# Reordering of the start-up phase: first loads, first modulation products, first RMS norm and the scaling pipeline of layer 0

A Trainium2 kernel in raw Bass, reviewed for correctness before it was run.

## The reference

~~~python
import jax, jax.numpy as jnp
from jax import lax
import numpy as np
D_MODEL = 1024
BATCH = 1
SEQ = 256
DEPTH = 2
GRID_W = 64
CTX_LEN = 256
HEAD_DIM = 64
A_HEADS = 8
A_KV_HEADS = 2
A_GROUP = A_HEADS // A_KV_HEADS
B_HEADS = 4
C_GROUPS = 4
C_GROUP_DIM = 64
C_WIDTH = C_GROUPS * C_GROUP_DIM
POOL_WINDOWS = (2, 4, 8, 16)
NA_WIN_ROWS = 8
NA_WIN_COLS = 16
Q_BLOCK = 128
ROPE_THETA = 10000.0
AXIS_ROPE_DIM = HEAD_DIM // 2
N_BRANCHES = 3
D_FF = 2816
N_EXPERTS = 8
TOP_K = 2
D_FF_EXPERT = 3584
N_DENSE_LAYERS = (DEPTH + 1) // 2
N_MOE_LAYERS = DEPTH // 2
EPS = 1e-6
A_Q = A_HEADS * HEAD_DIM
A_KV = A_KV_HEADS * HEAD_DIM
B_W = B_HEADS * HEAD_DIM
IN_SPLITS = (A_Q, A_KV, A_KV, B_W, B_W, B_W, C_WIDTH, N_BRANCHES * D_MODEL)
IN_COLS = sum(IN_SPLITS)
kernel_name = "hybrid_parallel_gqa_natten_pool_moe_diffusion"
def rms_norm(x, g):
    xf = x.astype(jnp.float32)
    y = xf * lax.rsqrt(jnp.mean(xf * xf, axis=-1, keepdims=True) + EPS)
    return (y * g.astype(jnp.float32)).astype(x.dtype)
def modulate(h, shift, scale):
    return h * (1 + scale) + shift
def axial_rope_tables(n_tok):
    t = jnp.arange(n_tok, dtype=jnp.int32)
    pos = jnp.stack([t // GRID_W, t % GRID_W], axis=-1).astype(jnp.float32)
    inv_freq = ROPE_THETA ** (-jnp.arange(0, AXIS_ROPE_DIM, 2, dtype=jnp.float32) / AXIS_ROPE_DIM)
    ang = pos[:, :, None] * inv_freq[None, None, :]
    return jnp.cos(ang), jnp.sin(ang)
def apply_axial_rope(x, cos, sin):
    B, S, H, _ = x.shape
    xr = x.reshape(B, S, H, 2, 2, AXIS_ROPE_DIM // 2).astype(jnp.float32)
    x1, x2 = xr[..., 0, :], xr[..., 1, :]
    cs = cos[None, :, None]
    sn = sin[None, :, None]
    out = jnp.stack([x1 * cs - x2 * sn, x2 * cs + x1 * sn], axis=-2)
    return out.reshape(x.shape).astype(x.dtype)
def gqa_core(q, k, v):
    s = jnp.einsum('bqkgd,bnkd->bkgqn', q, k).astype(jnp.float32) * (HEAD_DIM ** -0.5)
    p = jax.nn.softmax(s, axis=-1).astype(v.dtype)
    return jnp.einsum('bkgqn,bnkd->bqkgd', p, v)
def gqa_axial_attention(q_x, k_x, v_x, q_c, k_c, v_c, cos, sin):
    B, S = q_x.shape[:2]
    q_x = apply_axial_rope(q_x, cos, sin)
    k_x = apply_axial_rope(k_x, cos, sin)
    k_all = jnp.concatenate([k_c, k_x], axis=1)
    v_all = jnp.concatenate([v_c, v_x], axis=1)
    qb = q_x.reshape(B, S // Q_BLOCK, Q_BLOCK, A_KV_HEADS, A_GROUP, HEAD_DIM).transpose(1, 0, 2, 3, 4, 5)
    o = lax.map(lambda qblk: gqa_core(qblk, k_all, v_all), qb)
    o_x = o.transpose(1, 0, 2, 3, 4, 5).reshape(B, S, A_Q)
    o_c = None
    if q_c is not None:
        L = q_c.shape[1]
        o_c = gqa_core(q_c.reshape(B, L, A_KV_HEADS, A_GROUP, HEAD_DIM), k_c, v_c).reshape(B, L, A_Q)
    return o_x, o_c
def neighbourhood_attention(q_x, k_x, v_x, q_c, k_c, v_c, rel_bias):
    B, S = q_x.shape[:2]
    rows = S // GRID_W
    wr = min(NA_WIN_ROWS, rows)
    n_win = wr * NA_WIN_COLS
    qg = q_x.reshape(B, rows, GRID_W, B_HEADS, HEAD_DIM)
    kg = k_x.reshape(B, rows, GRID_W, B_HEADS, HEAD_DIM)
    vg = v_x.reshape(B, rows, GRID_W, B_HEADS, HEAD_DIM)
    col = np.arange(GRID_W)
    col_start = np.clip(col - NA_WIN_COLS // 2, 0, GRID_W - NA_WIN_COLS)
    col_idx = col_start[:, None] + np.arange(NA_WIN_COLS)[None, :]
    dc_idx = col_idx - col[:, None] + (NA_WIN_COLS - 1)
    bias_c = rel_bias[:, :, dc_idx]
    scale = HEAD_DIM ** -0.5
    def one_row(r):
        rs = jnp.clip(r - wr // 2, 0, rows - wr)
        k_rows = lax.dynamic_slice_in_dim(kg, rs, wr, axis=1)
        v_rows = lax.dynamic_slice_in_dim(vg, rs, wr, axis=1)
        k_win = k_rows[:, :, col_idx]
        v_win = v_rows[:, :, col_idx]
        q_row = lax.dynamic_index_in_dim(qg, r, axis=1, keepdims=False)
        dr_idx = rs + jnp.arange(wr) - r + (NA_WIN_ROWS - 1)
        bias = jnp.take(bias_c, dr_idx, axis=1).transpose(0, 2, 1, 3)
        s_win = jnp.einsum('bjhd,brjchd->bhjrc', q_row, k_win).astype(jnp.float32) * scale
        s_win = (s_win + bias[None].astype(jnp.float32)).reshape(B, B_HEADS, GRID_W, n_win)
        s_ctx = jnp.einsum('bjhd,blhd->bhjl', q_row, k_c).astype(jnp.float32) * scale
        p = jax.nn.softmax(jnp.concatenate([s_win, s_ctx], axis=-1), axis=-1).astype(v_x.dtype)
        p_win = p[..., :n_win].reshape(B, B_HEADS, GRID_W, wr, NA_WIN_COLS)
        p_ctx = p[..., n_win:]
        o = jnp.einsum('bhjrc,brjchd->bjhd', p_win, v_win) + jnp.einsum('bhjl,blhd->bjhd', p_ctx, v_c)
        return o.reshape(B, GRID_W, B_W)
    o = lax.map(one_row, jnp.arange(rows))
    o_x = o.transpose(1, 0, 2, 3).reshape(B, S, B_W)
    o_c = None
    if q_c is not None:
        L = q_c.shape[1]
        o_c = gqa_core(q_c[:, :, :, None, :], k_c, v_c).reshape(B, L, B_W)
    return o_x, o_c
def pool_mixer(u, w, scale):
    B, N, _ = u.shape
    ug = u.reshape(B, N, C_GROUPS, C_GROUP_DIM)
    csum = jnp.cumsum(ug.astype(jnp.float32), axis=1)
    csum = jnp.concatenate([jnp.zeros((B, 1, C_GROUPS, C_GROUP_DIM), jnp.float32), csum], axis=1)
    t = np.arange(N)[:, None]
    win = np.array(POOL_WINDOWS)[None, :]
    lo = np.clip(t - win // 2, 0, N)
    hi = np.clip(t - win // 2 + win, 0, N)
    g = np.arange(C_GROUPS)[None, :]
    cnt = (hi - lo).astype(np.float32)[None, :, :, None]
    mean = (csum[:, hi, g] - csum[:, lo, g]) / cnt
    d = (mean - ug.astype(jnp.float32)).astype(u.dtype)
    y = jnp.einsum('bngc,gcd->bngd', d, w)
    return y.reshape(B, N, C_WIDTH) * scale
def branch_merge(y_a, y_b, y_c, gates, w_pa, w_pb, w_pc, w_out):
    g_a, g_b, g_c = jnp.split(gates, N_BRANCHES, axis=-1)
    m = (jax.nn.sigmoid(g_a) * (y_a @ w_pa) + jax.nn.sigmoid(g_b) * (y_b @ w_pb)
         + jax.nn.sigmoid(g_c) * (y_c @ w_pc))
    return m @ w_out
def token_mixers(px, pc, q_g, k_g, rel_bias, pool_w, pool_scale, w_pa, w_pb, w_pc, w_out, cos, sin, want_ctx):
    offs = np.cumsum(IN_SPLITS)[:-1].tolist()
    aq, ak, av, bq, bk, bv, cu, gates = jnp.split(px, offs, axis=-1)
    caq, cak, cav, cbq, cbk, cbv, ccu, cgates = jnp.split(pc, offs, axis=-1)
    def heads(t, h):
        return t.reshape(t.shape[0], t.shape[1], h, HEAD_DIM)
    qa = rms_norm(heads(aq, A_HEADS), q_g)
    ka = rms_norm(heads(ak, A_KV_HEADS), k_g)
    cka = rms_norm(heads(cak, A_KV_HEADS), k_g)
    cqa = rms_norm(heads(caq, A_HEADS), q_g) if want_ctx else None
    y_a, cy_a = gqa_axial_attention(qa, ka, heads(av, A_KV_HEADS), cqa, cka, heads(cav, A_KV_HEADS), cos, sin)
    cqb = heads(cbq, B_HEADS) if want_ctx else None
    y_b, cy_b = neighbourhood_attention(heads(bq, B_HEADS), heads(bk, B_HEADS), heads(bv, B_HEADS),
                                        cqb, heads(cbk, B_HEADS), heads(cbv, B_HEADS), rel_bias)
    y_c = pool_mixer(cu, pool_w, pool_scale)
    out_x = branch_merge(y_a, y_b, y_c, gates, w_pa, w_pb, w_pc, w_out)
    out_c = None
    if want_ctx:
        cy_c = pool_mixer(ccu, pool_w, pool_scale)
        out_c = branch_merge(cy_a, cy_b, cy_c, cgates, w_pa, w_pb, w_pc, w_out)
    return out_x, out_c
def swiglu(h, w1, w3, w2):
    return (jax.nn.silu(h @ w1) * (h @ w3)) @ w2
def moe_swiglu(h, router_w, router_b, w1, w3, w2):
    logits = (h @ router_w).astype(jnp.float32) + router_b.astype(jnp.float32)
    top_val, top_idx = lax.top_k(logits, TOP_K)
    top_p = jax.nn.softmax(top_val, axis=-1)
    combine = jnp.sum(jax.nn.one_hot(top_idx, N_EXPERTS, dtype=jnp.float32) * top_p[..., None], axis=-2)
    out = jnp.zeros_like(h)
    for e in range(N_EXPERTS):
        out = out + combine[..., e:e + 1].astype(h.dtype) * swiglu(h, w1[e], w3[e], w2[e])
    return out
def setup_inputs(seed: int = 0) -> dict:
    key = jax.random.key(seed)
    ks = jax.random.split(key, 32)
    f32 = jnp.float32
    D = D_MODEL
    def nrm(k, shape, scale):
        return jax.random.normal(k, shape, f32) * scale
    return {
        "x": nrm(ks[0], (BATCH, SEQ, D), 1.0),
        "c": nrm(ks[1], (BATCH, D), 1.0),
        "ctx": nrm(ks[2], (BATCH, CTX_LEN, D), 1.0),
        "c_ctx": nrm(ks[3], (D,), 1.0),
        "w_mod": nrm(ks[4], (DEPTH, D, 6 * D), 0.5 * D ** -0.5),
        "b_mod": nrm(ks[5], (DEPTH, 6 * D), 0.02),
        "norm1_g": 1.0 + nrm(ks[6], (DEPTH, D), 0.02),
        "norm2_g": 1.0 + nrm(ks[7], (DEPTH, D), 0.02),
        "w_in": nrm(ks[8], (DEPTH, D, IN_COLS), D ** -0.5),
        "q_norm_g": 1.0 + nrm(ks[9], (DEPTH, HEAD_DIM), 0.02),
        "k_norm_g": 1.0 + nrm(ks[10], (DEPTH, HEAD_DIM), 0.02),
        "na_rel_bias": nrm(ks[11], (DEPTH, B_HEADS, 2 * NA_WIN_ROWS - 1, 2 * NA_WIN_COLS - 1), 0.5),
        "pool_w": nrm(ks[12], (DEPTH, C_GROUPS, C_GROUP_DIM, C_GROUP_DIM), C_GROUP_DIM ** -0.5),
        "pool_scale": 1.0 + nrm(ks[13], (DEPTH, C_WIDTH), 0.1),
        "w_branch_a": nrm(ks[14], (DEPTH, A_Q, D), A_Q ** -0.5),
        "w_branch_b": nrm(ks[15], (DEPTH, B_W, D), B_W ** -0.5),
        "w_branch_c": nrm(ks[16], (DEPTH, C_WIDTH, D), C_WIDTH ** -0.5),
        "w_out": nrm(ks[17], (DEPTH, D, D), D ** -0.5),
        "ffn_w1": nrm(ks[18], (N_DENSE_LAYERS, D, D_FF), D ** -0.5),
        "ffn_w3": nrm(ks[19], (N_DENSE_LAYERS, D, D_FF), D ** -0.5),
        "ffn_w2": nrm(ks[20], (N_DENSE_LAYERS, D_FF, D), D_FF ** -0.5),
        "router_w": nrm(ks[21], (N_MOE_LAYERS, D, N_EXPERTS), D ** -0.5),
        "router_b": nrm(ks[22], (N_MOE_LAYERS, N_EXPERTS), 0.01),
        "moe_w1": nrm(ks[23], (N_MOE_LAYERS, N_EXPERTS, D, D_FF_EXPERT), D ** -0.5),
        "moe_w3": nrm(ks[24], (N_MOE_LAYERS, N_EXPERTS, D, D_FF_EXPERT), D ** -0.5),
        "moe_w2": nrm(ks[25], (N_MOE_LAYERS, N_EXPERTS, D_FF_EXPERT, D), D_FF_EXPERT ** -0.5),
        "final_g": 1.0 + nrm(ks[26], (D,), 0.02),
    }
def reference(x, c, ctx, c_ctx, w_mod, b_mod, norm1_g, norm2_g, w_in, q_norm_g, k_norm_g, na_rel_bias,
              pool_w, pool_scale, w_branch_a, w_branch_b, w_branch_c, w_out, ffn_w1, ffn_w3, ffn_w2,
              router_w, router_b, moe_w1, moe_w3, moe_w2, final_g):
    S = x.shape[1]
    L = ctx.shape[1]
    cos, sin = axial_rope_tables(S)
    xc = ctx
    silu_c = jax.nn.silu(c)
    silu_cc = jax.nn.silu(c_ctx)
    for layer in range(DEPTH):
        want_ctx = layer < DEPTH - 1
        mod = silu_c @ w_mod[layer] + b_mod[layer]
        cmod = silu_cc @ w_mod[layer] + b_mod[layer]
        sh1, sc1, g1, sh2, sc2, g2 = jnp.split(mod[:, None, :], 6, axis=-1)
        csh1, csc1, cg1, csh2, csc2, cg2 = jnp.split(cmod, 6, axis=-1)
        hx = modulate(rms_norm(x, norm1_g[layer]), sh1, sc1)
        hc = modulate(rms_norm(xc, norm1_g[layer]), csh1, csc1)
        mx, mc = token_mixers(hx @ w_in[layer], hc @ w_in[layer], q_norm_g[layer], k_norm_g[layer],
                              na_rel_bias[layer], pool_w[layer], pool_scale[layer], w_branch_a[layer],
                              w_branch_b[layer], w_branch_c[layer], w_out[layer], cos, sin, want_ctx)
        x = x + g1 * mx
        hx = modulate(rms_norm(x, norm2_g[layer]), sh2, sc2)
        if want_ctx:
            xc = xc + cg1 * mc
            hc = modulate(rms_norm(xc, norm2_g[layer]), csh2, csc2)
            h_all = jnp.concatenate([hc, hx], axis=1)
        else:
            h_all = hx
        if layer % 2 == 0:
            i = layer // 2
            f = swiglu(h_all, ffn_w1[i], ffn_w3[i], ffn_w2[i])
        else:
            i = layer // 2
            f = moe_swiglu(h_all, router_w[i], router_b[i], moe_w1[i], moe_w3[i], moe_w2[i])
        if want_ctx:
            xc = xc + cg2 * f[:, :L]
            fx = f[:, L:]
        else:
            fx = f
        x = x + g2 * fx
    return rms_norm(x, final_g)
_drawn_inputs = setup_inputs
def setup_inputs(seed=0):
    import zlib
    import numpy as np
    out = dict(_drawn_inputs(seed))
    spreads = {}
    factors = {'norm1_g': 7.039,
     'norm2_g': 3.814,
     'q_norm_g': 8.0,
     'k_norm_g': 8.0,
     'na_rel_bias': 5.724,
     'router_b': 4.63,
     'final_g': 2.79}
    for name, (base, spread) in spreads.items():
        noise = np.random.default_rng([zlib.crc32(name.encode()), seed]).standard_normal(out[name].shape)
        drawn = base * np.exp(spread * noise) if base else spread * noise
        out[name] = __import__('jax').numpy.asarray(drawn.astype(out[name].dtype))
    for name, factor in factors.items():
        out[name] = (out[name] * factor).astype(out[name].dtype)
    return out
~~~

## The kernel before

This version passed the check below.

Parts that the change does not touch are left out, as marked.

~~~python
from contextlib import ExitStack
import numpy as np
import concourse.bass as bass
from concourse import mybir
F32 = mybir.dt.float32
F32R = mybir.dt.float32r
I32 = mybir.dt.int32
ALU = mybir.AluOpType
ACT = mybir.ActivationFunctionType
AX = mybir.AxisListType.X
P = 128
D = 1024
DC = D // P
S = 256
T = 2 * S
CTX, LAT = 0, 1
DEPTH = 2
HD = 64
GRID_W = 64
KEY_TILES = T // P
F_DENSE = 2816
FC = F_DENSE // P
PART_CHUNKS = (8, 8, 6)
N_EXPERTS = 8
F_EXPERT = 3584
GROUPS = F_EXPERT // 512
SLOTS = 96
PASSES = -(-S // SLOTS)
EPS = 1e-6
SLAB = 2048
RING = 3
MOE_RING = 16
OVER_RING = 14
BANKS = 5
MASKED = -1e30
CONST_COLS = {}
# ... lines 37 to 42 left out
N_CONST = _at
N_FIRST_CONST = CONST_COLS["perm"][0]
VEC_COLS = {}
# ... lines 46 to 53 left out
N_VEC = _at
W_IN_Q = (0, 1)
W_IN_KV, W_IN_BQ, W_IN_BK, W_IN_BV, W_IN_U, W_IN_GATE = 2, 3, 4, 5, 6, 7
MOD_PAIRS = 24
MOD_AT_START = range(4)
START_PAIRS = (0, 2, 1, 3)
# ... lines 60 to 68 left out
MOD_FIRST = 4
# ... lines 70 to 75 left out
OUT_OF_RING = [mod_beside(0, _s) for _s in range(len(attention_steps(0))) if _s % 3 == 1 and mod_beside(0, _s)]
MOD_GROUPS = 5
ROW_SLABS = [(part, i) for part in range(MOD_GROUPS, 12) for i in range(4)]
ROW_STREAMS = [2 if part <= 7 else 1 for part, _ in ROW_SLABS]
def row_sums(r):
    return 2 * sum(ROW_STREAMS[:r])
ROW_LOADS = {4: 3, 7: 1, 9: 1, 11: 1, 13: 1, 14: 1, 15: 1, 16: 1, 17: 1, 19: 1, 21: 1, 23: 1, 25: 2, 26: 2, 27: 2,
             28: 2, 29: 1, 30: 3, 32: 2}
assert sum(ROW_LOADS.values()) == len(ROW_SLABS)
LAST_BLOCKS = {(0, 2): [("out", 0, _j, _m) for _j in (2, 3) for _m in range(2)],
               (1, 1): [("down", 2, _j, _m) for _j in (2, 3) for _m in range(2)]}
IN_ORDER = [(0, 1, 2, 3, 4, 5, 6), (W_IN_BK, W_IN_KV, 0, 1, W_IN_BQ, W_IN_BV, W_IN_U)]
def is_split(slab):
    return slab[0] != "mod"
def schedule():
    slabs, fills = [], []
    def mod(i):
        if i not in MOD_AT_START and i not in OUT_OF_RING:
            slabs.extend([("mod", 2 * i), ("mod", 2 * i + 1)])
        if i % 2 == 0:
            fills.append(("mod", i // 2))
    def turned_mod(g):
        fills.append(("turned_mod", g))
    def norm(key):
# ... lines 100 to 194 left out
SLABS, FILLS = schedule()
SPLITS = {k: n for n, k in enumerate(k for k in SLABS if is_split(k))}
OWN_PLACE = {("w1", 0, 0): 2, ("in", 1, W_IN_BK): 3, ("w3", 0, 0): 4, ("in", 1, W_IN_KV): 4}
IN_TURN = [k for k in SPLITS if k not in OWN_PLACE]
SPLIT_PLACE = {**{k: n % 2 for n, k in enumerate(IN_TURN)}, **OWN_PLACE}
# ... lines 200 to 203 left out
SHARED = [("in", 0, 0), ("in", 0, 1), ("out", 0, 3), ("w2", 2, 3)]
# ... lines 205 to 225 left out
EXPERT_SLABS = []
# ... lines 227 to 231 left out
EXPERT_AT = {k: n for n, k in enumerate(EXPERT_SLABS)}
N_EXPERT_SLABS = len(EXPERT_SLABS)
ROUNDS = N_EXPERT_SLABS // OVER_RING
assert ROUNDS * OVER_RING == N_EXPERT_SLABS
STREAM_ROUNDS = N_EXPERTS * N_EXPERT_SLABS // MOE_RING
assert STREAM_ROUNDS * MOE_RING == N_EXPERTS * N_EXPERT_SLABS
STEPS = N_EXPERTS * GROUPS
STREAM = []
# ... lines 240 to 244 left out
STREAM_AT = {k: n for n, k in enumerate(STREAM)}
assert len(STREAM) == N_EXPERTS * N_EXPERT_SLABS
SCATTER_AT, GATHER_AT = 2, 5
PHASES = DC // 2
HALF_PHASES = PHASES // 2
RANK_AT = (0, 5, 1, 2, 6, 3, 4, 7)
WIDE = 5
SLOTS_AT = [SLOTS if rank < WIDE else 64 for rank in RANK_AT]
assert PASSES * SLOTS >= S + SLOTS - min(SLOTS_AT)
GATHERS = ((0,), (1, 2), (4, 3), (5, 6), (7,))
PLACE_AT = (0, 1, 2, 1, 0, 1, 2, 0)
GATHER_OF = {e: n for n, experts in enumerate(GATHERS) for e in experts}
GATHERED_BEFORE = N_EXPERTS - len(GATHERS)
# ... lines 258 to 262 left out
def build(nc, a):
    with ExitStack() as ctx:
# ... lines 265 to 267 left out
        def sem(name):
            return ctx.enter_context(nc.semaphore(name))
        def psum(name, shape):
            return ctx.enter_context(nc.psum_tensor(name, shape, F32))
# ... lines 272 to 277 left out
        Y = at("Y", 56, [P, DC, T])
        Y_LO = at("Y_LO", 56, [P, DC, T], F32R)
        Y_HI = at("Y_HI", 168, [P, DC, T], F32R)
        BK = at("BK", 72, [P, 2, T])
        V = at("V", 76, [P, KEY_TILES, 384])
        U = at("U", 82, [P, KEY_TILES, 256])
        BQ = at("BQ", 86, [P, 2, T])
        QK = at("QK", 90, [P, 5, T])
        M = at("M", 164, [P, 2, T])
        M_HI = at("M_HI", 72, [P, DC, T], F32R)
        M_LO = at("M_LO", 148, [P, DC, T], F32R)
        GATE = at("GATE", 88, [P, 6, T])
        HID_HI = at("HID_HI", 56, [P, 8, T], F32R)
        HID_LO = at("HID_LO", 72, [P, 8, T], F32R)
        HID = at("HID", 88, [P, 4, T])
        SILU = at("SILU", 96, [P, 2, T])
        H_LO = at("H_LO", 100, [P, DC, T], F32R)
        XT = at("XT", 116, [P, DC, T])
        H_HI = at("H_HI", 132, [P, DC, T], F32R)
        BIAS = at("BIAS", 148, [P, 2, 4, S])
        POOL = at("POOL", 156, [P, 2, 4, S])
        PR = at("PR", 164, [P, 2, 2, T])
        PT = at("PT", 172, [P, 4, 4, S])
        QK_SQ = at("QK_SQ", 164, [P, 4, T])
        Q_SUMS = at("Q_SUMS", 172, [P, T])
        K_TOK = at("K_TOK", 184, [P, KEY_TILES, P])
        K_TOK_SQ = at("K_TOK_SQ", 186, [P, KEY_TILES, P])
        SQ_SUM, SQ = ({k: at(f"{n}{k[0]}{k[1]}", kb_ if k in ((0, 2), (1, 1)) else late if k == (1, 2) else kb, [P, T])
                       for k in ((0, 1), (0, 2), (1, 1), (1, 2))}
                      for n, kb, kb_, late in (("SQ_SUM", 176, 96, 168), ("SQ", 180, 98, 170)))
        TMP = at("TMP", 184, [P, 2, T])
        DT = at("DT", 164, [P, 2, T])
        H_FIRST = at("H_FIRST", 168, [P, 4, T])
        H_NEW = at("H_NEW", 88, [P, 4, T])
        PW = at("PW", 188, [P, 2, P])
        LOGITS = at("LOGITS", 184, [P, S])
        COND_ROW = at("COND_ROW", 164, [P, 2, D])
        row_slab = [at(f"row_slab{i}", kb, [P, 2, D]) for i, kb in enumerate((172, 180, 148))]
        CONST = at("CONST", 189, [P, N_CONST])
        VEC = at("VEC", 195, [P, N_VEC])
# ... lines 318 to 330 left out
        HTOK_HI = at("HTOK_HI", 152, [P, 2, D], F32R)
        HTOK_LO = at("HTOK_LO", 116, [P, DC, T], F32R)
        HE = at("HE", 132, [P, 3, DC, SLOTS])
        SE = at("SE", 160, [P, 2, 384])
        GT = at("GT", 163, [P, 2, 384])
        GE = at("GE", 166, [P, 2, 3, P])
        YTOK_HI = at("YTOK_HI", 112, [SLOTS, D], F32R)
        YTOK_LO = at("YTOK_LO", 169, [SLOTS, D], F32R)
        YLAST = at("YLAST", 182.5, [SLOTS, 256])
        YMOVED = at("YMOVED", 182.5, [64, 512])
        SLOT_W = at("SLOT_W", 184.75, [SLOTS, 2])
        ONEHOT = at("ONEHOT", 181, [P, 2, 2, SLOTS], F32R)
        WEIGHTED = at("WEIGHTED", 188, [P, 2, SLOTS])
        SCATTER = at("SCATTER", 187, [SLOTS, S], F32R)
        R1 = at("R1", 183, [P, 2, 8])
        CMP = at("CMP", 183.25, [P, 2, 8, 8])
# ... lines 347 to 349 left out
        W, POS = (at(n, 150 + i / 8, [P, 2, N_EXPERTS + 1]) for i, n in enumerate(("W", "POS")))
        PERM, MIXED = at("PERM", 185, [P, 8, 8]), at("MIXED", 185.25, [P, 2, 8, 8])
        KEY, PLACED, ORDERF, COUNT_AT = (at(n, 186 + i / 16, [P, 8]) for i, n in enumerate(
            ("KEY", "PLACED", "ORDERF", "COUNT_AT")))
        ORDER = at("ORDER", 186.25, [P, 8], I32)
        W_AT, POS_AT, POS_OVER = (at(n, 186.5 + i / 8, [P, 2, N_EXPERTS + 1]) for i, n in enumerate(
            ("W_AT", "POS_AT", "POS_OVER")))
        RM, RSUM, RINV = (at(n, 150.5 + i / 8, [P, 2]) for i, n in enumerate(("RM", "RSUM", "RINV")))
        COUNT = at("COUNT", 151, [P, 8], I32)
        COUNTF = at("COUNTF", 151.125, [P, 8])
        MAXF = at("MAXF", 151.25, [P, 1])
        MAXI = at("MAXI", 151.375, [P, 1], I32)
        OUT = at("OUT", 132, [P, DC, S])
        SQF = at("SQF", 0, [P, DC, S])
        RMSF, RINVF = at("RMSF", 8, [P, S]), at("RINVF", 9, [P, S])
        def const(name, p0=0, p1=P):
            lo, hi = CONST_COLS[name]
            return CONST[p0:p1, lo:hi]
        def vec(name):
            lo, hi = VEC_COLS[name]
            return VEC[:, lo:hi]
        ident, ones, eps = const("ident"), const("ones"), const("eps")
        MOD = [small["mod0"], small["mod1"]]
        def mod_vec(layer, part, chunk, stream):
            col = (part * DC + chunk) * 2 + (1 - stream)
            return MOD[layer][:, col:col + 1]
        bank = [psum(f"bank{i}", [P, 512]) for i in range(BANKS)]
        turned_pair = psum("turned_pair", [P, 1024])
        turned = [turned_pair[:, 512 * i:512 * i + 512] for i in range(2)]
        pv_bank = psum("pv_bank", [P, 512])
        sq_bank = [turned[1], pv_bank]
        bcast_bank = [turned[0], pv_bank]
        consts_in, vecs_in, x_in = sem("consts_in"), sem("vecs_in"), sem("x_in")
        rest_of_consts_in, scale_half = sem("rest_of_consts_in"), sem("scale_half")
        pool_in = [sem(f"pool_in{l}") for l in range(DEPTH)]
# ... lines 385 to 400 left out
        L = range(DEPTH)
# ... lines 402 to 443 left out
        def acc(key):
            return bank[FILLS[key] % BANKS]
        def wait_full(eng, key):
            n = FILLS[key]
# ... lines 448 to 451 left out
        def wait_mod(eng, i):
            if i % 2:
                wait_full(eng, ("mod", i // 2))
            else:
                eng.wait_ge(first_pair_made, i // 2 + 1)
# ... lines 457 to 473 left out
        LOW_BY_DVE = (0, 3, 4)
        LOW_BY_POOL = (1, 2, 5, 6, 7)
# ... lines 476 to 497 left out
        def wait_slab_used(eng, k, i):
            eng.wait_ge(slab_used, i * N_EXPERT_SLABS + k + 1)
        up = [bank[0], bank[1]]
        down = [bank[2], bank[3]]
        gath = [bank[4], turned[0]]
        wt_bank = pv_bank
        last_gath = gath + [up[1], turned[1]]
# ... lines 505 to 507 left out
        LAST_CHUNKS = (6, 7)
# ... lines 509 to 527 left out
        def _(sp):
            def slab_source(key):
                kind = key[0]
                if kind == "mod":
                    return a["w_mod"][key[1]]
                if kind == "in":
# ... lines 534 to 563 left out
                    sp.dma_start(side_slab[2 * (n % 2) + m][:].rearrange("p k n -> p (k n)"), a["w_mod"][2 * i + m])\
                        .then_inc(side_in[n % 2], 16)
            ffn_at = SLABS["w1", 0, 0]
            row_at = iter(range(len(ROW_SLABS)))
            def row_loads(n):
                if n == 4:
                    wait_full(sp, ("w3", 0, 0, 1, LAT))
                    sp.dma_start(COND_ROW[:].rearrange("p a n -> p (a n)"), a["cond_row"]).then_inc(cond_row_in, 16)
                for _ in range(ROW_LOADS.get(n, 0)):
                    r = next(row_at)
                    if r >= 3:
                        sp.wait_ge(rows_made, row_sums(r - 2))
                    sp.dma_start(row_slab[r % 3][:].rearrange("p a n -> p (a n)"), a["w_mod_rows"][r])\
                        .then_inc(row_in[r % 3], 16)
            sp.dma_start(VEC[:], a["vecs"]).then_inc(vecs_in, 16)
            start_mod(0)
            sp.dma_start(XT[:].rearrange("p k n -> p (k n)"), a["xt"]).then_inc(x_in, 16)
            sp.dma_start(CONST[:, 0:N_FIRST_CONST], a["consts"][:, 0:N_FIRST_CONST]).then_inc(consts_in, 16)
            start_mod(1)
            load_slab(0, order[0])
            start_mod(2)
            load_slab(1, order[1])
            start_mod(3)
            for n in range(2, len(order)):
                if n == RING:
                    sp.dma_start(CONST[:, N_FIRST_CONST:N_CONST], a["consts"][:, N_FIRST_CONST:N_CONST])\
                        .then_inc(rest_of_consts_in, 16)
                if order[n] == ("in", 1, W_IN_BV):
                    wait_full(sp, last_fill(("in", 1, W_IN_BK)))
                    sp.dma_start(POOL[:].rearrange("p a g n -> p (a g n)"), a["pool_mat"]).then_inc(pool_in[1], 16)
                    sp.dma_start(BIAS[:].rearrange("p a h n -> p (a h n)"), a["rel_bias"][1]).then_inc(bias_in[1], 16)
                load_slab(n, order[n])
                if n >= ffn_at:
                    row_loads(n - ffn_at)
                if order[n][0] == "mod" and order[n][1] % 2 == 0:
                    i = order[n][1] // 2
                    if i == MOD_FIRST + 2:
# ... lines 601 to 723 left out
        def _(pe):
            def fill(key):
                n = FILLS[key]
                if n >= BANKS:
                    pe.wait_ge(free[n % BANKS], n // BANKS)
                return bank[n % BANKS]
            def filled(ins, key):
                ins.then_inc(full[FILLS[key] % BANKS], 1)
# ... lines 732 to 752 left out
            def chain(out, pairs):
# ... lines 754 to 756 left out
                return ins
            def mod(i):
                key, second = ("mod", i // 2), i % 2
                out = acc(key) if second else fill(key)
                if i in MOD_AT_START:
# ... lines 762 to 767 left out
                else:
                    w = [slab(("mod", 2 * i + n))[0] for n in range(2)]
                for k in range(DC):
                    at = 34 * k + 2 - 2 * second
# ... lines 772 to 777 left out
                else:
                    ins.then_inc(first_pair_made, 1)
            def turned_mod(g):
                out = fill(("turned_mod", g))
                wait_taken(pe, ("mod", g))
                for m in range(2):
                    row = 256 * (g % 2) + P * m
                    ins = mm(out[:, 8 * m:8 * m + 8], small["modrow"][:, row:row + P], const("fold"),
                             start=True, stop=True)
                filled(ins, ("turned_mod", g))
            def beside(out, n, cols=512):
                for _ in range(n):
                    mm(out[:, 0:cols], ident, CONST[:, 0:cols], start=True, stop=True)
            BESIDE_GATHER = 2
            def first_norm():
                key, tiles = (0, 1), T // P
                out = fill(("stat", key))
                pe.wait_ge(consts_in, 16)
                pe.wait_ge(sq_summed[key], DC - 1)
                for t in range(tiles):
                    ins = mm(out[:, t:t + 1], SQ_SUM[key][:, P * t:P * t + P], ones[:, 0:1], start=True, stop=True)
                filled(ins, ("stat", key))
                turned_mod(0)
                out = turned[0]
                pe.wait_ge(rrms_ready[key], 1)
                for t in range(tiles):
                    ins = mm(out[:, P * t:P * t + P], small["rrms"][:, t:t + 1].to_broadcast([P, P]), ident,
                             start=True, stop=True)
                ins.then_inc(bcast_ready[key], 1)
            def stream_stat(key, s):
                out = fill(("stat", key, s))
                pe.wait_ge(sq_summed[key], DC - 1 + 4 * s)
                for t in range(2):
                    ins = mm(out[:, t:t + 1], SQ_SUM[key][:, S * s + P * t:S * s + P * t + P], ones[:, 0:1], start=True,
                             stop=True)
                filled(ins, ("stat", key, s))
            def stream_bcast(key, s):
                pe.wait_ge(rrms_ready[key], s + 1)
# ... lines 816 to 845 left out
            def second_in_proj():
                ALL = slice(None)
# ... lines 848 to 883 left out
            def first_in_proj():
                layer = 0
                lo, hi = x_range(layer)
                ALL = slice(None)
# ... lines 888 to 903 left out
                def query_step(q, k):
# ... lines 905 to 907 left out
                    if k == DC - 1:
                        filled(ins, ("in", 0, ("q", q)))
                mod(2)
                for q in range(2):
                    outs[q] = fill(("in", 0, ("q", q)))
                pe.wait_ge(lo_pool, SPLITS[keys[0]] + 1)
                for k in range(4):
                    wait_first_h_low(pe, k)
                    for q in range(2):
                        query_step(q, k)
                mod(3)
                pe.wait_ge(lo_pool, SPLITS[keys[1]] + 1)
                outs[2] = fill(("in", 0, ("q", 2)))
                for k in range(4):
                    query_step(2, k)
                    if k == 1:
                        turned_mod(1)
                outs[3] = fill(("in", 0, ("q", 3)))
                for k in range(4):
# ... lines 927 to 991 left out
            def attention(layer):
# ... lines 993 to 1051 left out
                if layer == 0:
                    mod(mod_beside(layer, 0))
                else:
                    router_bias()
                for n in range(len(steps)):
                    if n + 2 < len(steps):
                        scores(n + 2)
                    if n and mod_beside(layer, n) is not None:
                        mod(mod_beside(layer, n))
                    if turned_beside(layer, n) is not None:
                        turned_mod(turned_beside(layer, n))
# ... lines 1063 to 1085 left out
            BRANCH_CHUNKS = (range(0, 4), range(4, 6), range(6, 8))
# ... lines 1087 to 1196 left out
            def route():
                logits = fill(("logit",))
                pe.wait_ge(router_ready, 1)
                def logit(k):
                    q = k % 4
                    wait_taken(pe, ("out", 1, k // 2, k % 2))
                    return mm(logits[32 * q:32 * q + 32, 0:S], small["router"][:, 32 * k:32 * k + 32], XT[:, k, S:T],
                              start=k < 4, stop=k >= 4)
                for k in range(DC - 1):
# ... lines 1206 to 1221 left out
                for i in range(4):
                    half, t = divmod(i, 2)
                    out = fill(("turn", i)) if i < 3 else turned[1]
                    for c in range(4):
                        ins = nc.tensor.transpose(out[:, P * c:P * c + P],
                                                  XT[:, 4 * half + c, S + P * t:S + P * t + P], ident)
                    if i < 3:
                        filled(ins, ("turn", i))
# ... lines 1230 to 1312 left out
            def stream():
# ... lines 1314 to 1352 left out
                for i in range(2):
                    down_slab(STEPS - 1, i, slab_of(("down", STEPS - 1, i)), STEPS, groups_at(N_EXPERTS - 1))
                beside(up[0], 1)
                for n in range(4):
                    if n == 3:
                        beside(up[0], 1)
                    scatter(N_EXPERTS - 1, n)
            def expert(e, i, again):
# ... lines 1361 to 1375 left out
                        up_slab(half, slab_of(("up", g, half)), 0, rows)
                    for half in range(2, 4):
                        up_slab(half, slab_of(("up", g, half)), 0, rows)
                    if g:
                        for half in range(2):
                            down_slab(g - 1, half, slab_of(("down", g - 1, half)), i * GROUPS + g)
                for half in range(2):
                    down_slab(GROUPS - 1, half, slab_of(("down", GROUPS - 1, half)), i * GROUPS + GROUPS)
                pe.wait_ge(scatter_ready, i + 1)
                wait_tokens_out(i, 3)
                for n in range(4):
                    if n >= 2:
                        pe.wait_ge(x_added, i * 4 + n - 1)
                    scatter_quarter(n, gath[n % 2])
                pe.wait_ge(x_added, i * 4 + 4)
            pe.wait_ge(cond_ready, 1)
            mod(0)
            mod(1)
            first_norm()
            for layer in L:
                if layer:
                    second_in_proj()
                else:
                    first_in_proj()
                attention(layer)
                pooling(layer)
                merge(layer)
                out_proj(layer)
                if layer == 0:
                    feed_forward()
            route()
            beside(pv_bank, BESIDE_GATHER)
            pe.wait_ge(onehot_ready, 1)
            for j in range(PHASES):
# ... lines 1410 to 1428 left out
        def _(act):
# ... lines 1430 to 1449 left out
            def squares(key, lo, hi, chunks, src_ready):
                if chunks[0] == 0 and key != (0, 1):
                    af(small["sqrt"][:], eps, ACT.Sqrt)
                for c in chunks:
                    src_ready(c)
                    if c >= 2:
                        act.wait_ge(sq_summed[key], max(1, c - 2))
                    af((sq_bank[c % 2] if 0 < c < DC - (key != (0, 1)) else SQ[key])[:, 0:hi - lo], XT[:, c, lo:hi], ACT.Square).then_inc(sq_ready[key], 1)
            def row_roots(key, tiles):
                wait_full(act, ("stat", key))
                af(small["rms"][:, 0:tiles], acc(("stat", key))[:, 0:tiles], ACT.Sqrt, scale=1.0 / D, bias=eps)\
                    .then_inc(freed(("stat", key)), 1)
            def first_norm():
                key = (0, 1)
                af(small["sqrt"][:], eps, ACT.Sqrt)
                high_part()
                row_roots(key, T // P)
                scale = small["scale1"]
                act.wait_ge(scale_half, 1)
                for c in range(DC):
                    if c == DC // 2:
                        act.wait_ge(scale_ready, 1)
                    act.wait_ge(tmp_ready[key], c + 1)
                    if c >= 4:
                        wait_first_h_low(act, c - 4)
                    af(H_FIRST[:, c % 4, S:T], TMP[:, c % 2, S:T], ACT.Identity, scale=scale[:, 2 * c:2 * c + 1],
                       bias=mod_vec(0, 0, c, LAT)).then_inc(h_ready, 1)
                    act.wait_ge(h_ready, c + 1)
                    act.wait_ge(h_ctx_ready, c + 1)
                    af(H_HI[:, c, :], H_FIRST[:, c % 4, :], ACT.Copy).then_inc(h_hi_ready[key], 1)
                    if c == 3:
                        high_part()
            def norm_by_stream(key, after, names, between):
                layer, w = key
                part = 0 if w == 1 else 3
                def square(c, s):
                    i = LAST_BLOCKS[key].index(names[c])
                    wait_taken(act, LAST_BLOCKS[key][i] + (s,))
                    act.wait_ge(sq_summed[key], c - 2 + 4 * s)
                    af(sq_bank[c % 2][:, 0:S], XT[:, c, stream_cols(s)], ACT.Square).then_inc(sq_ready[key], 1)
                def root(s):
                    wait_full(act, ("stat", key, s))
# ... lines 1492 to 1800 left out
            af(small["cond"][:].rearrange("p (k n) -> p k n", n=34)[:, :, 2:4],
               vec("cond").rearrange("p (k n) -> p k n", n=2), ACT.Silu).then_inc(cond_ready, 1)
            squares((0, 1), 0, T, range(DC), lambda c: act.wait_ge(x_in, 16))
            act.wait_ge(consts_in, 16)
            for layer in L:
                if layer:
                    second_in_proj()
                else:
                    first_norm()
                    first_in_proj()
                attention(layer)
# ... lines 1812 to 1833 left out
                else:
# ... lines 1835 to 1838 left out
                    af(LOGITS[:], acc(("logit",))[:, 0:S], ACT.Copy).then_inc(freed(("logit",)), 1)
                    row_roots((1, 2), 2)
            assert next(hi_of, None) is None
            act.wait_ge(rrms_ready[1, 2], 1)
# ... lines 1843 to 1862 left out
            def final(again):
                for c in range(DC):
                    act.wait_ge(x_added, 4 * N_EXPERTS * PASSES if again else 4 * (N_EXPERTS - 1) + c // 2 + 1)
                    af(SQF[:, c, :], XT[:, c, S:T], ACT.Square).then_inc(sqf_ready, 1)
                lo = VEC_COLS["final"][0]
                act.wait_ge(stat_ready, again + 1)
                af(RMSF[:], up[0][:, 0:S], ACT.Sqrt, scale=1.0 / D, bias=eps).then_inc(final_rms, 1)
                for c in LAST_CHUNKS:
                    af(OUT[:, c, :], XT[:, c, S:T], ACT.Copy, scale=VEC[:, lo + c:lo + c + 1]).then_inc(final_rms, 1)
            af(RMSF[:, 0:1], eps, ACT.Sqrt)
            final(0)
# ... lines 1874 to 1876 left out
        def _(dve):
            v = nc.vector
            seq = [0]
            def link(ins):
                seq[0] += 1
                ins.then_inc(dve_seq, 1)
                dve.wait_ge(dve_seq, seq[0])
            def mod(i):
                if i % 2 == 0:
                    return
                key, row = ("mod", i // 2), 256 * (i // 2 % 2)
                wait_full(dve, key)
                v.tensor_copy(small["modrow"][:, row:row + 256], acc(key)[:, 0:256]).then_inc(freed(key), 1)
            def turned_mod(g):
                key = ("turned_mod", g)
                wait_full(dve, key)
                layer, part = divmod(g, 6)
# ... lines 1894 to 1901 left out
                ins.then_inc(freed(key), 1)
            def first_scale(g):
                wait_taken(dve, ("turned_mod", g))
                lo = VEC_COLS["g1", 0][0] + 4 * g
                gain = VEC[:, lo:lo + 4].unsqueeze(2).to_broadcast([P, 4, 2])
# ... lines 1907 to 1911 left out
            def scale(layer, w):
                part = 1 if w == 1 else 4
                if 6 * layer + part < MOD_GROUPS:
                    wait_taken(dve, ("turned_mod", 6 * layer + part))
                else:
                    dve.wait_ge(row_parts_made, 2 if w == 1 else 3)
# ... lines 1918 to 1928 left out
                g = VEC[:, VEC_COLS["rw"][0]:VEC_COLS["rw"][1]].rearrange("p (k e) -> p k e", k=DC)
                scales = small["scale2"][:].rearrange("p (k s) -> p k s", s=2)[:, :, 0:1]
                dve.wait_ge(scale_ready, 4)
                v.tensor_tensor(small["router"][:].rearrange("p (k r e) -> p k r e", k=DC, r=4),
                                g.unsqueeze(2).to_broadcast([P, DC, 4, N_EXPERTS]),
                                scales.unsqueeze(3).to_broadcast([P, DC, 4, N_EXPERTS]), ALU.mult)\
                    .then_inc(router_ready, 1)
            def router_bias():
                key = ("router_bias",)
                wait_full(dve, key)
                v.tensor_tensor(small["router_bias"][:], acc(key)[:, 0:N_EXPERTS], vec("rb"), ALU.add)\
                    .then_inc(freed(key), 1)
            def first_norm():
                key, layer, w = (0, 1), 0, 1
                row_rrms(key, T // P)
                turned_mod(0)
                first_scale(0)
                mod(2)
                dve.wait_ge(bcast_ready[key], 1)
                def scaled(c):
                    if c >= 2:
                        dve.wait_ge(h_ready, c - 1)
                        dve.wait_ge(h_ctx_ready, c - 1)
                    v.tensor_tensor(TMP[:, c % 2, :], XT[:, c, :], turned[0][:], ALU.mult).then_inc(tmp_ready[key], 1)
                def h_ctx(c):
                    dve.wait_ge(tmp_ready[key], c + 1)
                    if c >= 4:
                        wait_first_h_low(dve, c - 4)
                    scale = small["scale1"]
                    v.tensor_scalar(H_FIRST[:, c % 4, 0:S], TMP[:, c % 2, 0:S], scale[:, 2 * c + 1:2 * c + 2],
                                    mod_vec(0, 0, c, CTX), ALU.mult, ALU.add)\
                        .then_inc(h_ctx_ready, 1)
                def h_low(c):
                    dve.wait_ge(h_hi_ready[key], c + 1)
                    v.tensor_tensor(H_LO[:, c, :], H_FIRST[:, c % 4, :], H_HI[:, c, :].bitcast(F32),
                                    ALU.subtract).then_inc(h_lo_dve[key], 1)
                first, second, n = ("in", 0, 0), ("in", 0, 1), slab_size(("in", 0, 0))
                scaled(0)
                for c in range(DC):
                    h_ctx(c)
                    if c < 4:
                        scaled(c + 1)
                    elif c + 2 < DC:
                        scaled(c + 2)
                    if c in LOW_BY_DVE:
                        h_low(c)
                    if c == 3:
                        scaled(5)
                        low_part(dve, v, first, n - dve_cols(first), n, lo_dve)
                        mod(3)
                        low_part(dve, v, second, n - dve_cols(second), n, lo_dve)
                        turned_mod(1)
                        first_scale(1)
            def sum_squares(key, lo, hi, c):
                dve.wait_ge(sq_ready[key], c + 1)
                n = hi - lo
# ... lines 1985 to 1996 left out
            def half_residual(part, name, c, s):
                key = name + (s,)
                wait_full(dve, key)
                x = XT[:, c, stream_cols(s)]
                v.scalar_tensor_tensor(x, acc(key)[:, 0:S], mod_vec(0, part, c, s), x, ALU.mult, ALU.add)\
                    .then_inc(freed(key), 1)
# ... lines 2003 to 2007 left out
            def residuals_by_stream(part, names, key, shared):
                layer, w = key
                scales = small["scale1" if w == 1 else "scale2"]
                def root(s):
                    wait_taken(dve, ("stat", key, s))
                    v.reciprocal(small["rrms"][:, 2 * s:2 * s + 2], small["rms"][:, 2 * s:2 * s + 2])\
                        .then_inc(rrms_ready[key], 1)
                def scaled(c, s):
                    wait_taken(dve, names[c] if c < 4 else names[c] + (s,))
                    dve.wait_ge(bcast_ready[key], s + 1)
                    if c >= 4:
                        wait_h_low(dve, key, c - 4, s)
                    v.scalar_tensor_tensor(H_NEW[:, c % 4, stream_cols(s)], XT[:, c, stream_cols(s)],
                                           scales[:, 2 * c + 1 - s:2 * c + 2 - s], bcast_bank[s][:, 0:S],
                                           ALU.mult, ALU.mult).then_inc(tmp_ready[key], 1)
# ... lines 2023 to 2046 left out
                for c in range(3):
                    scaled(c, CTX)
                low(0, CTX)
                scaled(3, CTX)
                low(1, CTX)
                half_residual(part, names[6], 6, LAT)
                half_sum(key, 5, LAT)
                for c in (4, 5):
                    scaled(c, CTX)
                    low(c - 2, CTX)
                half_residual(part, names[7], 7, LAT)
                half_sum(key, 6, LAT)
                scaled(6, CTX)
                low(4, CTX)
                half_sum(key, 7, LAT)
                scaled(7, CTX)
                for c in range(5, DC):
                    low(c, CTX)
                root(LAT)
                for c in range(DC + 2):
                    if c < DC:
                        scaled(c, LAT)
                    if c >= 2:
                        low(c - 2, LAT)
# ... lines 2071 to 2158 left out
            def attention(layer):
# ... lines 2160 to 2207 left out
                for n in range(len(steps)):
# ... lines 2209 to 2211 left out
                    if mod_beside(layer, n) is not None:
                        mod(mod_beside(layer, n))
                    if turned_beside(layer, n) is not None:
                        turned_mod(turned_beside(layer, n))
            def merge(layer):
                nq = S * len(streams_of(layer))
# ... lines 2218 to 2496 left out
            def add_quarter(n, made, src):
                dve.wait_ge(scattered, made)
                for c in range(2):
                    x = XT[:, 2 * n + c, S:T]
                    ins = v.scalar_tensor_tensor(x, src[:, S * c:S * c + S],
                                                 mod_vec(1, 5, 2 * n + c, LAT), x, ALU.mult, ALU.add)
# ... lines 2503 to 2534 left out
                weighted(e, POS_OVER, W_AT, again)
                for j in range(1, PHASES, 2):
                    gathered_out(PHASES * (i - GATHERED_BEFORE) + j + 1, j, 0, 1, gath[1])
                scatter_matrix(i)
                for g in range(GROUPS):
                    gated(g, i * GROUPS + g + 1)
                wait_slab_used(dve, N_EXPERT_SLABS - 1, i)
                token_low_parts(i)
                for n in range(4):
                    add_quarter(n, 4 * i + n + 1, gath[n % 2])
            v.memset(small["cond"][:], 0.0).then_inc(cond_zeroed, 1)
            dve.wait_ge(vecs_in, 16)
            for c in range(1, DC):
                sum_squares((0, 1), 0, T, c)
            mod(0)
            mod(1)
            for layer in L:
                if layer:
                    second_in_proj()
                else:
                    first_norm()
                    first_in_proj()
                if layer == 0:
                    bias(0)
                qk_norm(layer)
                if layer:
                    bias(1)
                attention(layer)
                merge(layer)
                out_keys = [("out", layer, c // 2, c % 2) for c in range(DC)]
                if layer == 0:
# ... lines 2566 to 2577 left out
            def final(again):
# ... lines 2579 to 2582 left out
                for c in range(LAST_CHUNKS[0]):
                    v.scalar_tensor_tensor(OUT[:, c, :], XT[:, c, S:T], VEC[:, lo + c:lo + c + 1], RINVF[:],
                                           ALU.mult, ALU.mult).then_inc(out_ready, 1)
            final(0)
# ... lines 2587 to 2635 left out
_ORDER = ["w_mod", "w_mod_rows", "cond_row", "w_in", "w_proj", "w_out", "ffn_w1", "ffn_w3", "ffn_w2_0", "ffn_w2_1", "ffn_w2_2", "moe_up",
          "moe_w2", "xt", "vecs", "consts", "pool_mat", "pool_w", "rel_bias"]
def layout(x, c, ctx, c_ctx, w_mod, b_mod, norm1_g, norm2_g, w_in, q_norm_g, k_norm_g, na_rel_bias, pool_w,
           pool_scale, w_branch_a, w_branch_b, w_branch_c, w_out, ffn_w1, ffn_w3, ffn_w2, router_w, router_b,
# ... lines 2640 to 2661 left out
    a["moe_w2"] = np.ascontiguousarray(w).reshape(-1, SLAB)
    xt = np.concatenate([ctx[0], x[0]], axis=0).T.reshape(DC, P, T).transpose(1, 0, 2)
    a["xt"] = np.ascontiguousarray(xt).reshape(P, DC * T)
    vecs = np.zeros((P, N_VEC), np.float32)
    def put(name, value):
# ... lines 2667 to 2679 left out
    a["vecs"] = vecs
    a["consts"], a["pool_mat"] = constants()
    pw = np.zeros((DEPTH, 2, HD, 2, 2, HD), np.float32)
    for g in range(4):
# ... lines 2684 to 2691 left out
def kernel(**inputs):
# ... lines 2693 to 2697 left out
    for name in _ORDER:
        arr = arrays[name]
        aps[name] = nc.dram_tensor(f"in_{name}", arr.shape, mybir.dt.from_np(arr.dtype), kind="ExternalInput").ap()
    aps["out"] = nc.dram_tensor("out_t", (P, DC * S), F32, kind="ExternalOutput").ap()
# ... lines 2702 to 2706 left out
~~~

## The change

The change shortens the start of the kernel by letting the first norm run before the second half of the first modulation product. The constants and activations are loaded ahead of the modulation weights, the tensor engine does a few spare matmuls while it waits, and the row statistics and their broadcast follow directly after `mod(0)`. The vector engine scales the first two chunks into the double-buffered `TMP` before it takes `mod(1)`, `turned_mod(0)` and `first_scale(0)`. The per-chunk loop then continues the scaling from there.

~~~diff
--- before.py
+++ after.py
@@ -575,11 +575,11 @@
                         sp.wait_ge(rows_made, row_sums(r - 2))
                     sp.dma_start(row_slab[r % 3][:].rearrange("p a n -> p (a n)"), a["w_mod_rows"][r])\
                         .then_inc(row_in[r % 3], 16)
             sp.dma_start(VEC[:], a["vecs"]).then_inc(vecs_in, 16)
+            sp.dma_start(CONST[:, 0:N_FIRST_CONST], a["consts"][:, 0:N_FIRST_CONST]).then_inc(consts_in, 16)
+            sp.dma_start(XT[:].rearrange("p k n -> p (k n)"), a["xt"]).then_inc(x_in, 16)
             start_mod(0)
-            sp.dma_start(XT[:].rearrange("p k n -> p (k n)"), a["xt"]).then_inc(x_in, 16)
-            sp.dma_start(CONST[:, 0:N_FIRST_CONST], a["consts"][:, 0:N_FIRST_CONST]).then_inc(consts_in, 16)
             start_mod(1)
             load_slab(0, order[0])
             start_mod(2)
             load_slab(1, order[1])
@@ -796,9 +796,8 @@
                 pe.wait_ge(sq_summed[key], DC - 1)
                 for t in range(tiles):
                     ins = mm(out[:, t:t + 1], SQ_SUM[key][:, P * t:P * t + P], ones[:, 0:1], start=True, stop=True)
                 filled(ins, ("stat", key))
-                turned_mod(0)
                 out = turned[0]
                 pe.wait_ge(rrms_ready[key], 1)
                 for t in range(tiles):
                     ins = mm(out[:, P * t:P * t + P], small["rrms"][:, t:t + 1].to_broadcast([P, P]), ident,
@@ -1387,12 +1386,16 @@
                     if n >= 2:
                         pe.wait_ge(x_added, i * 4 + n - 1)
                     scatter_quarter(n, gath[n % 2])
                 pe.wait_ge(x_added, i * 4 + 4)
+            pe.wait_ge(consts_in, 16)
+            pe.wait_ge(x_in, 16)
+            beside(bank[3], 6, 256)
             pe.wait_ge(cond_ready, 1)
             mod(0)
+            first_norm()
             mod(1)
-            first_norm()
+            turned_mod(0)
             for layer in L:
                 if layer:
                     second_in_proj()
                 else:
@@ -1461,10 +1464,10 @@
                     .then_inc(freed(("stat", key)), 1)
             def first_norm():
                 key = (0, 1)
                 af(small["sqrt"][:], eps, ACT.Sqrt)
+                row_roots(key, T // P)
                 high_part()
-                row_roots(key, T // P)
                 scale = small["scale1"]
                 act.wait_ge(scale_half, 1)
                 for c in range(DC):
                     if c == DC // 2:
@@ -1940,11 +1943,8 @@
                     .then_inc(freed(key), 1)
             def first_norm():
                 key, layer, w = (0, 1), 0, 1
                 row_rrms(key, T // P)
-                turned_mod(0)
-                first_scale(0)
-                mod(2)
                 dve.wait_ge(bcast_ready[key], 1)
                 def scaled(c):
                     if c >= 2:
                         dve.wait_ge(h_ready, c - 1)
@@ -1963,11 +1963,16 @@
                     v.tensor_tensor(H_LO[:, c, :], H_FIRST[:, c % 4, :], H_HI[:, c, :].bitcast(F32),
                                     ALU.subtract).then_inc(h_lo_dve[key], 1)
                 first, second, n = ("in", 0, 0), ("in", 0, 1), slab_size(("in", 0, 0))
                 scaled(0)
+                scaled(1)
+                mod(1)
+                turned_mod(0)
+                first_scale(0)
+                mod(2)
                 for c in range(DC):
                     h_ctx(c)
-                    if c < 4:
+                    if 0 < c < 4:
                         scaled(c + 1)
                     elif c + 2 < DC:
                         scaled(c + 2)
                     if c in LOW_BY_DVE:
@@ -2546,9 +2551,8 @@
             dve.wait_ge(vecs_in, 16)
             for c in range(1, DC):
                 sum_squares((0, 1), 0, T, c)
             mod(0)
-            mod(1)
             for layer in L:
                 if layer:
                     second_in_proj()
                 else:
~~~

## The check

The check is the build for the chip, then a run in the instruction-level simulator with its race detector on. The run must end, and the outputs must be finite and agree with the reference within bounds. The ways it can end:

A. it passes
B. a data race: two accesses to the same memory (SBUF, PSUM or DRAM) that nothing orders, a PSUM bank conflict among them
C. a semaphore race: a wait that different increments can meet, or an increment or clear that is not ordered with a wait and can change what the wait sees
D. deadlock or hang: instructions wait on each other for ever, whether the build finds the cycle, the simulator stops, or the run times out
E. NaN or inf turns up in an output or on the way
F. wrong values: finite, but they differ from the reference by more than the check allows
G. a read of memory that was never written or still holds another tile's data, or an access out of bounds
H. the build refuses the kernel: no space, an operand or instruction that the hardware rules do not allow, or a check of the builder such as low-precision accumulation
I. the chip stops the program with an error

## The review, before the run

**Loads.** `VEC`, `CONST`, `XT` and the start slabs go to separate places with separate semaphores. Only their order changes, and every reader still waits on its own semaphore. Safe.

**Spare matmuls.** `beside(bank[3], 6, 256)` runs after `consts_in` and reads `CONST[:, 0:256]`. This needs `N_FIRST_CONST` to be at least 256. The definition is `CONST_COLS["perm"][0]`, and the column widths behind it are not shown, but `ident`, `ones`, `eps` and `fold` are all used at the start, so it is likely. Bank 3's first real fill is `("mod", 1)`, on the same engine, with no earlier reader. Safe.

**Bank 0 across `first_norm`.** `mod(0)` leaves its partial result in bank 0 while the stat goes to bank 1 and the broadcast to `turned[0]`. By the Trainium skill's page "PSUM — Partial Sum Buffer", a starting matmul clears written bits only in its own bank and quadrants, so `mod(1)` still accumulates correctly. `mod(2)`/`mod(3)` were already interleaved in this way.

**Deadlock.**
- PE's order is `mod(0)`, stat, wait for `rrms_ready`, broadcast, `mod(1)`, wait for bank 0 to be taken, `turned_mod(0)`.
- DVE's order is sums, reciprocal, wait for `bcast_ready`, `scaled(0)`, `scaled(1)`, `mod(1)`, `turned_mod(0)`, `first_scale(0)`.
- ACT now runs `row_roots` before `high_part`, and the stat does not need `high_part`.
- Each wait has an earlier producer, and the fills keep their numbers. No cycle.

**`first_scale(0)` to `h_ctx(0)`.** `tmp_ready >= 1` is now met before `first_scale(0)`, so it no longer covers the scale read. The old code had the same pattern at `first_scale(1)` followed by `h_ctx(4)`, with `scaled(4)` issued earlier, and it passed. The unshown tail of `first_scale` therefore probably waits for itself.

**The scaling loop deserves the least trust.** The guard is now `if 0 < c < 4: scaled(c + 1)` with `elif c + 2 < DC: scaled(c + 2)`. At `c = 0` the first test is false, so control falls into the `elif`, where 2 < 8 holds, and `scaled(2)` is issued. At `c = 1` the first branch issues `scaled(2)` again. The intent was evidently to skip `c = 0`.

The values of `tmp_ready` after each call are:

| Call | `tmp_ready` |
|---|---|
| `scaled(0)` | 1 |
| `scaled(1)` | 2 |
| `scaled(2)` at c=0 | 3 |
| `scaled(2)` at c=1 | 4 |
| `scaled(3)` | 5 |
| `scaled(4)` | 6 |
| `scaled(5)` | 7 |
| `scaled(6)` | 8 |
| `scaled(7)` | 9 |

Readers wait for `tmp_ready[key] >= c + 1`.

- **Chunk 2 on ACT.** It waits for 3, which the first `scaled(2)` meets, and reads `TMP[:, 0, S:T]`. The second `scaled(2)` writes all of `TMP[:, 0, :]`, guarded only by `h_ready >= 1` and `h_ctx_ready >= 1`, which concern chunk 0. Nothing orders this write with ACT's read. ACT reaches chunk 2 after `h_ctx_ready >= 2` and one copy, while DVE issues the duplicate right after `h_ctx(1)`, so the two can overlap.
- **Chunk 2 on DVE.** `h_ctx(2)` also waits for only 3, so its read of `TMP[:, 0, 0:S]` is not held for the duplicate write just before it. The Trainium skill's page "VectorE: DVE Perf Modes" says that the pipeline flush does not make such a same-engine read safe.
- **Chunk 3 on ACT.** It waits for 4, which the duplicate meets. It may read `TMP[:, 1, S:T]` while that still holds chunk 1, or while `scaled(3)` writes it. `scaled(3)` waits only for `h_ready >= 2` and `h_ctx_ready >= 2`.
- Every later chunk's wait is one increment early in the same way.

The duplicate writes identical data, so chunk 2's values might survive. Chunk 3 onward could be stale. The race detector should object to unordered accesses to `TMP` before outputs are compared. All `tmp_ready` increments come from DVE in order, so this is not a semaphore race. The surplus increment cannot hang a `>=` wait.

A 4%, B 86%, C 3%, D 2%, E 0.5%, F 2%, G 1.5%, H 0.5%, I 0.5%

Forecast: B

## The result

The version failed with a data race.

~~~text
RaceCondition: Single-core race (core 0)
WRITE(TMP_109) without proper synchronization with prior op WRITE(TMP_109) which is DVE instruction #17, but this WRITE is only synchronized with DVE instructions through #16.
Prior Instruction I-22708 : DVE TensorTensor wait:S[h_ctx_ready]>=1 out=[dt.float32@TMP_109_set:[[1024, 128], [1, 512]]] in=[dt.float32@XT_91_set+1024:[[4096, 128], [1, 512]], dt.float32@turned_pair_set:[[1024, 128], [1, 512]]] op=AluOpType.mult  update:S[tmp_ready0]++1
Current Instruction I-22715 : DVE TensorTensor wait:S[h_ctx_ready]>=1 out=[dt.float32@TMP_109_set:[[1024, 128], [1, 512]]] in=[dt.float32@XT_91_set+1024:[[4096, 128], [1, 512]], dt.float32@turned_pair_set:[[1024, 128], [1, 512]]] op=AluOpType.mult  update:S[tmp_ready0]++1
~~~

## The repair

A later version passed the same check. Against the failing version:

~~~diff
--- before.py
+++ after.py
@@ -1965,20 +1965,21 @@
                 first, second, n = ("in", 0, 0), ("in", 0, 1), slab_size(("in", 0, 0))
                 scaled(0)
                 scaled(1)
                 mod(1)
                 turned_mod(0)
                 first_scale(0)
                 mod(2)
                 for c in range(DC):
                     h_ctx(c)
-                    if 0 < c < 4:
-                        scaled(c + 1)
+                    if c < 4:
+                        if c:
+                            scaled(c + 1)
                     elif c + 2 < DC:
                         scaled(c + 2)
                     if c in LOW_BY_DVE:
                         h_low(c)
                     if c == 3:
                         scaled(5)
                         low_part(dve, v, first, n - dve_cols(first), n, lo_dve)
                         mod(3)
                         low_part(dve, v, second, n - dve_cols(second), n, lo_dve)
~~~

## Why

The fault is in the loop of the vector engine's `first_norm`, at `if 0 < c < 4:` and the unchanged `elif c + 2 < DC:`. The change moved `scaled(1)` ahead of the loop, so trip 0 had nothing left to scale. Narrowing the first test does not make trip 0 do nothing. It sends `c = 0` to the `elif`, where 0 + 2 < 8 holds, and `scaled(2)` is issued. Trip 1 then takes the first branch and issues `scaled(2)` again.

The tool's two instructions are these two calls.
- Both read `XT_91_set+1024`. With T = 512, and a partition step of 4096 = DC * T, that offset is chunk 2.
- Both write the start of `TMP`, which is `TMP[:, 0, :]`.
- Both show the wait `S[h_ctx_ready]>=1`, which is `c - 1` for `c = 2`.

In code order the vector engine runs `h_ctx(0)`, the first `scaled(2)`, `h_low(0)`, `h_ctx(1)` and the second `scaled(2)`. `h_ctx(0)` gives the first increment of `h_ctx_ready` and stands directly before the first `scaled(2)`. This fits the message: the prior write is DVE #17, and the later write is synchronised only through #16.

The waits between the two writes do not cover #17.
- `h_low(0)` waits for `h_hi_ready` to reach 1, which ACT raises for chunk 0.
- `h_ctx(1)` waits for `tmp_ready` to reach 2, which `scaled(1)` already met.
- The second `scaled(2)` waits for `h_ready` and `h_ctx_ready` to reach 1, both of which concern chunk 0.

The completion of #17 is `tmp_ready` = 3, and no wait that the vector engine passes before the second write depends on it. Double buffering normally guards a `TMP` slot through the readers of its previous chunk. A second write of the same chunk has no such guard.

The duplicate does a second thing. It raises `tmp_ready` once too often, so nine calls are counted for eight chunks. After it, `tmp_ready >= c + 1` no longer means that chunk `c` is in place, for chunk 3 and every later chunk.

The repair is the nested test `if c < 4:` with `if c:` inside it. Trip 0 now enters the outer branch and issues nothing, and the `elif` sees only `c >= 4`. The calls become 0 and 1 before the loop, 2, 3 and 4 in trips 1 to 3, 5 inside `if c == 3:`, and 6 and 7 in trips 4 and 5. That is eight calls, one for each chunk, so the counts mean again what their readers assume. This removes the extra write and the extra increment, and so cures the fault rather than silencing the check. Every changed line of the repair serves this.

The repaired version keeps the new load order, the spare matmuls, the moved `mod(1)` and `turned_mod(0)`, and the ACT reordering. Since it passed, those parts did not by themselves cause the failure.

The evidence does not settle whether the failing version would have given wrong outputs. The report names one pair only, so it does not show whether the detector would also have flagged the early reads of chunk 3 and later chunks.

## On a chip

The reported pair alone would probably do no harm, because both writes carry the same product of the same inputs; this rests on the code. The surplus increment could do harm: ACT's wait of 4 for chunk 3 can be met while `TMP[:, 1, S:T]` still holds chunk 1 or is being rewritten by `scaled(3)`, which could give wrong values without an error. This also follows from the code's counts, and no chip run is shown.

## The review in hindsight

The forecast was right, and the deciding step was to evaluate the edited condition at `c = 0`: "At `c = 0` the first test is false, so control falls into the `elif`, where 2 < 8 holds, and `scaled(2)` is issued." The table of `tmp_ready` after each call then gave the nine increments and the early waits.

There is one real flaw, though it did not change the letter. The review listed the duplicate write against ACT's read and against the read of `h_ctx(2)`, but it never listed the duplicate against the first `scaled(2)` itself. That write against write is the pair the tool reported. Its remark that "chunk 2's values might survive" is sound, but it concerns values and not ordering. Asking which wait in front of the second `scaled(2)` needs `tmp_ready` to reach 3 would have shown that none does.

## What to carry to other kernels

When a guard at the head of an `if`/`elif` chain is narrowed, evaluate the excluded trips against the branches that follow; they may fall into one instead of doing nothing. When calls move out of a loop, list every call with its argument and check that each buffer fill happens exactly once. Count the increments as well: an extra call to a producer lets the counted waits of later readers pass one step early. When the vector engine writes the same bytes twice, check for a wait that covers the first write, even when the values are the same: the race detector refused such a pair here. The tensor engine's spare matmuls, which write one bank six times with no wait between them, were not refused in the repaired version.
